# A change to a kernel

A Trainium2 kernel in raw Bass. Each change is traced through the code before it is run; then its result is given, and at the end why.

## The inputs

From the reference program:

~~~python
D_MODEL = 1024
BATCH = 1
SEQ = 2048
DEPTH = 1
CHUNK = 64
QBLOCK = 128
EPS = 1e-6
D_MIX_A = D_MODEL
HGRN_EXPAND = 128
HGRN_HEADS = D_MIX_A // HGRN_EXPAND
HGRN_DK = HGRN_EXPAND
HGRN_DV = D_MIX_A // HGRN_HEADS
D_MIX_B = D_MODEL
SB_HEAD_DIM = 64
SB_HEADS = D_MIX_B // SB_HEAD_DIM
D_MIX = D_MIX_A + D_MIX_B
IN_WIDTHS = (HGRN_HEADS * HGRN_DK, HGRN_HEADS * HGRN_DK, D_MIX_A, D_MIX_A,
             D_MIX_B, D_MIX_B, D_MIX_B, D_MIX_B)
D_IN = sum(IN_WIDTHS)
IN_OFFSETS = tuple(int(v) for v in np.cumsum(IN_WIDTHS)[:-1])
kernel_name = "hybrid_hgrn2_stickbreaking_adaln_trunk"
_drawn_inputs = setup_inputs
def setup_inputs(seed: int = 0) -> dict:
    key = jax.random.key(seed)
    ks = jax.random.split(key, 12)
    f32 = jnp.float32
    x = jax.random.normal(ks[0], (BATCH, SEQ, D_MODEL), f32)
    c = jax.random.normal(ks[1], (BATCH, D_MODEL), f32)
    w_ada = jax.random.normal(ks[2], (DEPTH, D_MODEL, 3 * D_MODEL), f32) * (0.5 * D_MODEL ** -0.5)
    b_ada = jax.random.normal(ks[3], (DEPTH, 3 * D_MODEL), f32) * 0.01
    norm_g = 1.0 + 0.01 * jax.random.normal(ks[4], (DEPTH, D_MODEL), f32)
    w_in = jax.random.normal(ks[5], (DEPTH, D_MODEL, D_IN), f32) * D_MODEL ** -0.5
    lb_logits = jax.random.normal(ks[6], (DEPTH, HGRN_HEADS * HGRN_DK), f32)
    hgrn_norm_g = 1.0 + 0.01 * jax.random.normal(ks[7], (DEPTH, HGRN_DV), f32)
    sb_norm_g = 1.0 + 0.01 * jax.random.normal(ks[8], (DEPTH, SB_HEAD_DIM), f32)
    w_out = jax.random.normal(ks[9], (DEPTH, D_MIX, D_MODEL), f32) * D_MIX ** -0.5
    final_g = 1.0 + 0.01 * jax.random.normal(ks[10], (D_MODEL,), f32)
    return {"x": x, "c": c, "w_ada": w_ada, "b_ada": b_ada, "norm_g": norm_g,
            "w_in": w_in, "lb_logits": lb_logits, "hgrn_norm_g": hgrn_norm_g,
            "sb_norm_g": sb_norm_g, "w_out": w_out, "final_g": final_g}
def setup_inputs(seed=0):
    import zlib
    import numpy as np
    out = dict(_drawn_inputs(seed))
    spreads = {}
    factors = {'b_ada': 7.178, 'norm_g': 8.0, 'hgrn_norm_g': 8.0, 'sb_norm_g': 8.0, 'final_g': 5.845}
    for name, (base, spread) in spreads.items():
        noise = np.random.default_rng([zlib.crc32(name.encode()), seed]).standard_normal(out[name].shape)
        drawn = base * np.exp(spread * noise) if base else spread * noise
        out[name] = __import__('jax').numpy.asarray(drawn.astype(out[name].dtype))
    for name, factor in factors.items():
        out[name] = (out[name] * factor).astype(out[name].dtype)
    return out
~~~

## The kernel

This version passes the check below. Parts that the changes do not touch are left out, as marked.

~~~python
from contextlib import ExitStack
import concourse.bass as bass
from concourse import mybir
F32 = mybir.dt.float32
F32R = mybir.dt.float32r
I32 = mybir.dt.int32
BF16 = mybir.dt.bfloat16
ALU = mybir.AluOpType
ACT = mybir.ActivationFunctionType
AX = mybir.AxisListType
P = 128
D = 1024
SEQ = 2048
KD = D // P
TB = SEQ // P
TG = SEQ // 512
EPS = 1e-6
GH = 8
GD = 128
SH = 16
SD = 64
NHEAD = GH + SH
WC = 256
NCH = 8 * D // WC
CH_T = D // WC
KO = 2 * D // P
NLEV = 8
NPRED = 6
class Mem:
    def __init__(self, nc, stack):
        self.nc, self.stack = nc, stack
    def sb(self, name, shape, dt=F32):
        return self.stack.enter_context(self.nc.sbuf_tensor(name, shape, dt))
    def ps(self, name, shape):
        return self.stack.enter_context(self.nc.psum_tensor(name, shape, F32))
    def sem(self, name):
        return self.stack.enter_context(self.nc.semaphore(name))
def condition(nc, io, keep, h_hi, h_lo):
    with ExitStack() as stack:
        m = Mem(nc, stack)
        AC = 256
# ... lines 42 to 67 left out
        sq_ready = m.sem("sq_ready")
# ... lines 69 to 78 left out
        with nc.Block() as block:
            @block.sync
            def _(sp):
# ... lines 82 to 105 left out
            def _(pe):
                def modulation(n):
# ... lines 108 to 110 left out
                    for k in range(KD):
                        mm = nc.tensor.matmul(mod_ps[n % 2][:, 0:AC], c_act[:, k, :], ada[:, n % 3, k, :],
# ... lines 113 to 117 left out
                for g in range(TG):
                    pe.wait_ge(xn_ready, 4 * (g + 1))
                    for k in range(KD):
# ... lines 121 to 123 left out
                        for b in range(4):
                            mm = nc.tensor.transpose(xt_ps[n % 4][:, b * P:(b + 1) * P],
# ... lines 126 to 129 left out
            def _(act):
# ... lines 131 to 162 left out
            def _(dve):
# ... lines 164 to 228 left out
            def _(pool):
# ... lines 230 to 237 left out
def project(nc, io, keep, h_hi, h_lo, scr):
    with ExitStack() as stack:
# ... lines 240 to 258 left out
        passed = m.sem("w_passed")
# ... lines 260 to 262 left out
        with nc.Block() as block:
            @block.gpsimd
            def _(pool):
# ... lines 266 to 277 left out
            def _(pe):
                nc.tensor.sem_inc(u_ready, 16)
                def tile(c, j, par, feature):
                    pe.wait_ge(u_taken, 8 * c + j + 1)
                    if feature:
                        cg, tp = j // 4, j % 4
                        n = 0
                        for wt, ht in ((w_hi, h_hi), (w_hi, h_lo), (w_lo, h_hi)):
                            for k in range(KD):
                                mm = nc.tensor.matmul(u_ps[j][:, :], wt[:, par, k, cg * P:(cg + 1) * P],
                                                      ht[:, k, tp * 512:(tp + 1) * 512], start=(n == 0), stop=(n == 3 * KD - 1))
                                n += 1
                    else:
                        for b in range(2):
                            tb = 2 * j + b
                            n = 0
                            for wt, ht in ((w_hi, h_hi), (w_hi, h_lo), (w_lo, h_hi)):
                                for k in range(KD):
                                    mm = nc.tensor.matmul(u_ps[j][:, b * WC:(b + 1) * WC], ht[:, k, tb * P:(tb + 1) * P],
# ... lines 297 to 307 left out
            def _(act):
# ... lines 309 to 326 left out
            def _(dve):
                nc.vector.sem_inc(u_taken, 8)
                for t, (name, feature, _) in enumerate(PROJ):
                    with nc.vector.Fori(t * CH_T // 2, (t + 1) * CH_T // 2) as i:
                        for par, j in tiles():
# ... lines 332 to 337 left out
                            elif name == "gf":
                                hd = (i - t * CH_T // 2) * 4 + (par * 2 + j // 4)
# ... lines 340 to 358 left out
            def _(sp):
# ... lines 360 to 395 left out
def hgrn(nc, io, keep, scr, o_scr):
    with ExitStack() as stack:
# ... lines 398 to 401 left out
        val = m.sb("hi", [P, 2, TB, GD])
        gat = m.sb("hg", [P, 2, TB, GD])
# ... lines 404 to 407 left out
        og = m.sb("hog", [P, 2, TB, GD])
        sqr = m.sb("hsqr", [P, 2, 512])
        mask = m.sb("hmask", [P, NPRED, P], I32)
        ps = [[m.ps(f"hps{e}{b}", [P, 512]) for b in range(4)] for e in range(2)]
# ... lines 412 to 415 left out
        val_in = [m.sem(f"val_in{e}") for e in range(2)]
        gat_in = [m.sem(f"gat_in{e}") for e in range(2)]
# ... lines 418 to 422 left out
        sq_ready = m.sem("hsq_ready")
        red_ready = m.sem("hred_ready")
        st_step = m.sem("st_step")
        passed = m.sem("h_passed")
        og_ready = m.sem("og_ready")
        og_stored = [m.sem(f"og_stored{e}") for e in range(2)]
        n_two = GH // 4
# ... lines 430 to 433 left out
        def count(i, u, each, c):
            return i * (2 * each) + (u * each + c)
        def tot_at(e, j):
            if j == 0:
                return f[:, e, :]
            lo = SEQ - (SEQ >> (j - 1))
            return tot[:, e, lo:lo + (SEQ >> j)]
        def level_views(t, e, j, side):
            return t[:, e, :].rearrange("p (b s m) -> p b s m", s=2, m=1 << j)[:, :, side, :]
        def pair_tot(e, j, side):
            nb = SEQ >> (j + 1)
            one = tot_at(e, j).rearrange("p (b s) -> p b s", s=2)[:, :, side]
            return one.unsqueeze(2).to_broadcast([P, nb, 1 << j])
        with nc.Block() as block:
            @block.sync
            def _(sp):
                sp.sem_inc(og_stored[0], 16)
                sp.sem_inc(og_stored[1], 16)
                def load_qkf(i, u, first):
                    for e in range(2):
                        rows = bass.ds(i * (4 * P) + (2 * u + e) * P, P)
                        if u >= 2:
                            sp.wait_ge(mm_ready[e], count(i, u - 2, MB, MB))
                        if first:
                            sp.dma_start(k[:, e, :], scr["gf"][1][rows, :]).then_inc(k_in[e], 16)
                        sp.dma_start(q[:, 2 * (u % 2) + e, :], scr["gq"][0][rows, :]).then_inc(q_in[2 * (u % 2) + e], 16)
                        if e == 0 and not first:
                            sp.wait_ge(q_level, count(i, u - 1, 2 * NLEV, 4))
                            sp.wait_ge(k_level, count(i, u - 1, KL, 2))
                        sp.dma_start(f[:, e, :], scr["gf"][0][rows, :]).then_inc(f_in[e], 16)
                    for e in range(2):
                        if not first:
                            rows = bass.ds(i * (4 * P) + (2 * u + e) * P, P)
                            sp.wait_ge(mm_ready[e], count(i, u - 1, MB, 4 * (T_ + 1)))
                            sp.dma_start(k[:, e, :], scr["gf"][1][rows, :]).then_inc(k_in[e], 16)
                def load_vg(i, u, e, first):
                    cols = bass.ds(i * (4 * GD) + (2 * u + e) * GD, GD)
                    if not first:
                        sp.wait_ge(mm_ready[e], count(i, u - 1, MB, MB))
                    sp.dma_start(val[:, e], scr["gi"][0][:, :, cols].rearrange("b p n -> p b n")).then_inc(val_in[e], 16)
                    if not first:
                        sp.wait_ge(og_ready, count(i, u - 1, 8, 4 * (e + 1)))
                    sp.dma_start(gat[:, e], scr["gg"][0][:, :, cols].rearrange("b p n -> p b n")).then_inc(gat_in[e], 16)
                def store(i, u, e):
                    sp.wait_ge(og_ready, count(i, u, 8, 4 * (e + 1)))
                    cols = bass.ds(i * (4 * GD) + (2 * u + e) * GD, GD)
                    sp.dma_start(o_scr[:, :, cols].rearrange("b p n -> p b n"), og[:, e]).then_inc(og_stored[e], 16)
# ... lines 481 to 493 left out
                for e in range(2):
                    store(n_two - 1, 1, e)
                    sp.wait_ge(og_stored[e], 16 * (2 * n_two + 1))
            @block.tensor
            def _(pe):
                ident = keep["ident"]
                with nc.tensor.Fori(0, n_two) as i:
                    for u in range(2):
                        for s in range(STEPS):
                            for e in range(2):
                                if s == 0:
                                    pe.wait_ge(k_in[e], count(i, u, 16, 16))
                                    pe.wait_ge(q_in[2 * u + e], i * 16 + 16)
                                elif s <= NLEV:
                                    pe.wait_ge(q_level, count(i, u, 2 * NLEV, 2 * (s - 1) + e + 1))
                                    if s >= 2:
                                        pe.wait_ge(k_level, count(i, u, KL, 2 * (s - 2) + e + 1))
                                elif s == DS_:
                                    pe.wait_ge(val_in[e], count(i, u, 16, 16))
                                for b in range(4):
                                    pe.wait_ge(bank_free[e][b], count(i, u, STEPS, s + 1))
                                    for r in range(4):
                                        c = 4 * b + r
                                        out = ps[e][b][:, r * P:(r + 1) * P]
                                        toks = slice(c * P, (c + 1) * P)
                                        if s == NLEV - 1:
                                            half = slice(c * P, c * P + P // 2)
                                            last = slice(c * P + P // 2, (c + 1) * P)
                                            mm = nc.tensor.matmul(out[0:P // 2, P // 2:P], k[:, e, half], q[:, 2 * u + e, last],
                                                                  start=True, stop=True)
                                        elif s < NLEV:
                                            mm = nc.tensor.matmul(out, k[:, e, toks], q[:, 2 * u + e, toks], start=True, stop=True)
                                        elif s == T_:
                                            mm = nc.tensor.transpose(out, k[:, e, toks], ident[:, :])
                                        elif s == DS_:
                                            if c < TB - 1:
                                                mm = nc.tensor.matmul(out, kt[:, e, c, :], val[:, e, c, :], start=True, stop=True)
                                        else:
                                            mm = nc.tensor.matmul(out, sc[:, e, toks], val[:, e, c, :], start=True, stop=(c == 0))
                                            if c > 0:
                                                mm = nc.tensor.matmul(out, q[:, 2 * u + e, toks], state[:, e, c, :], start=False, stop=True)
                                    mm.then_inc(mm_ready[e], 1)
            @block.scalar
            def _(act):
                with nc.scalar.Fori(0, n_two) as i:
                    for u in range(2):
                        for s in (6, 7, T_, O_):
                            for e in range(2):
                                for b in range(4):
                                    act.wait_ge(mm_ready[e], count(i, u, MB, 4 * s + b + 1))
                                    src = ps[e][b][:, :].rearrange("p (c n) -> p c n", c=4)
                                    dst = sc[:, e, b * 512:(b + 1) * 512].rearrange("p (c n) -> p c n", c=4)
                                    if s == 6:
                                        nc.scalar.activation(dst[0:32, :, 32:64], src[0:32, :, 32:64], ACT.Copy)
                                        nc.scalar.activation(dst[64:96, :, 96:128], src[64:96, :, 96:128],
                                                             ACT.Copy).then_inc(bank_free[e][b], 1)
                                    elif s == 7:
                                        nc.scalar.activation(dst[0:64, :, 64:128], src[0:64, :, 64:128],
                                                             ACT.Copy).then_inc(bank_free[e][b], 1)
                                    elif s == T_:
                                        nc.scalar.activation(kt[:, e, 4 * b:4 * b + 4, :], src, ACT.Copy).then_inc(bank_free[e][b], 1)
                                    else:
                                        act.wait_ge(red_ready, count(i, u, 8, 4 * e + b + 1))
                                        nc.scalar.activation(sqr[:, b % 2, :], ps[e][b][:, :], ACT.Square).then_inc(sq_ready, 1)
            @block.gpsimd
            def _(pool):
                with nc.gpsimd.Fori(0, n_two) as i:
                    for u in range(2):
                        for s in range(1, NLEV):
                            for e in range(2):
                                j = s - 1
                                if j == 0:
                                    pool.wait_ge(f_in[e], count(i, u, 16, 16))
                                if j > 0:
                                    pool.wait_ge(k_level, count(i, u, KL, 2 * (s - 2) + e + 1))
                                pool.wait_ge(q_level, count(i, u, 2 * NLEV, 2 * (s - 1) + e + 1))
                                nc.gpsimd.tensor_tensor(tot_at(e, j + 1), tot_at(e, j).rearrange("p (b s) -> p b s", s=2)[:, :, 0],
                                                        tot_at(e, j).rearrange("p (b s) -> p b s", s=2)[:, :, 1], ALU.mult)
                                pool.wait_ge(mm_ready[e], count(i, u, MB, 4 * (s + 1)))
# ... lines 573 to 575 left out
            def _(dve):
# ... lines 577 to 579 left out
                for e in range(2):
                    for b in range(4):
                        nc.vector.sem_inc(bank_free[e][b], 1)
                nc.vector.sem_inc(red_ready, 2)
                dve.wait_ge(mask_in, 16)
                dve.wait_ge(zeroed, 3)
                with nc.vector.Fori(0, n_two) as i:
                    for u in range(2):
                        for s in range(NLEV):
                            for e in range(2):
                                if s < NPRED:
                                    for b in range(4):
                                        dve.wait_ge(mm_ready[e], count(i, u, MB, 4 * s + b + 1))
                                        nc.vector.sem_inc(passed, 1)
                                        dst = sc[:, e, b * 512:(b + 1) * 512].rearrange("p (c n) -> p c n", c=4)
                                        nc.vector.copy_predicated(dst, mask[:, s, :].unsqueeze(1).to_broadcast([P, 4, P]),
                                                                  ps[e][b][:, :].rearrange("p (c n) -> p c n", c=4)).then_inc(bank_free[e][b], 1)
                                else:
                                    dve.wait_ge(mm_ready[e], count(i, u, MB, 4 * (s + 1)))
                                if s == 0:
                                    dve.wait_ge(f_in[e], count(i, u, 16, 16))
                                    nc.vector.tensor_tensor(q[:, 2 * u + e, :], q[:, 2 * u + e, :], f[:, e, :], ALU.mult).then_inc(q_level, 1)
                                else:
                                    j = s - 1
                                    dve.wait_ge(q_level, count(i, u, 2 * NLEV, 2 * (s - 1) + e + 1))
                                    if j > 0:
                                        dve.wait_ge(k_level, count(i, u, KL, 2 * (s - 2) + e + 1))
                                    qq = level_views(q, 2 * u + e, j, 1)
                                    nc.vector.tensor_tensor(qq, qq, pair_tot(e, j, 0), ALU.mult).then_inc(q_level, 1)
                        for e in range(2):
                            decay = tot_at(e, 7)
                            dve.wait_ge(k_level, count(i, u, KL, KL - 1 + e))
                            for c in range(TB - 1):
                                b, r = c // 4, c % 4
                                if r == 0:
                                    dve.wait_ge(mm_ready[e], count(i, u, MB, 4 * DS_ + b + 1))
                                if c > 0:
                                    dve.wait_ge(st_step, count(i, u, 2 * (TB - 1), e * (TB - 1) + c))
                                nc.vector.scalar_tensor_tensor(state[:, e, c + 1, :], state[:, e, c, :], decay[:, c:c + 1],
                                                               ps[e][b][:, r * P:(r + 1) * P], ALU.mult, ALU.add).then_inc(st_step, 1)
                                if r == 3 or c == TB - 2:
                                    dve.wait_ge(st_step, count(i, u, 2 * (TB - 1), e * (TB - 1) + c + 1))
                                    nc.vector.sem_inc(bank_free[e][b], 1)
                        for e in range(2):
                            dve.wait_ge(gat_in[e], count(i, u, 16, 16))
                            dve.wait_ge(og_stored[e], count(i, u, 16, 16))
                            for b in range(4):
                                dve.wait_ge(sq_ready, count(i, u, 8, 4 * e + b + 1))
                                nc.vector.tensor_reduce(keep["stats"][:, bass.ds(i * (4 * TB) + ((2 * u + e) * TB + 4 * b), 4)],
                                                        sqr[:, b % 2, :].rearrange("p (c n) -> p c n", c=4), AX.X,
                                                        ALU.add).then_inc(red_ready, 1)
                                nc.vector.tensor_tensor(og[:, e, 4 * b:4 * b + 4, :], ps[e][b][:, :].rearrange("p (c n) -> p c n", c=4),
                                                        gat[:, e, 4 * b:4 * b + 4, :], ALU.mult).then_inc(og_ready, 1)
                                dve.wait_ge(og_ready, count(i, u, 8, 4 * e + b + 1))
                                nc.vector.sem_inc(bank_free[e][b], 1)
def stick(nc, io, keep, scr, o_scr):
    pieces = []
    for qb in range(TB):
        end = (qb + 1) * P
        cut = 0 if end <= D else (512 if end <= D + 512 else D)
        pieces.append((qb, cut, end - cut))
        if cut:
            pieces.append((qb, 0, cut))
    NP = len(pieces)
    PP = 2 * NP
    parts = [[(lo + a, min(512, width - a)) for a in range(0, width, 512)] for _, lo, width in pieces]
    before = [sum(len(x) for x in parts[:n]) for n in range(NP)]
    NS = sum(len(x) for x in parts)
    SS = 2 * NS
    SCALE = float(SD) ** -0.5
    with ExitStack() as stack:
        m = Mem(nc, stack)
        q = m.sb("aq", [P, 2, SEQ], F32R)
        k_hi = m.sb("ak_hi", [P, 2, SEQ], F32R)
# ... lines 654 to 699 stand in the diff
            with eng.Fori(0, n_it - 1) as i:
                for n in range(LAG_OUT, PP + LAG_OUT):
                    step(i, n, False)
            for n in range(LAG_OUT, PP + LAG_OUT):
                step(n_it - 1, n, True)
        def there(n, last):
            return 0 <= n and not (last and n >= PP)
        with nc.Block() as block:
            @block.sync
            def _(sp):
# ... lines 710 to 716 stand in the diff
                                           (k_hi, 1, scr["sk"][0]), (k_lo, 0, scr["sk"][1]), (k_lo, 1, scr["sk"][1])):
                        sp.dma_start(dst[half * SD:(half + 1) * SD, e, :].bitcast(F32), src[rows, :]).then_inc(qk_in[e], 16)
# ... lines 719 to 725 stand in the diff
                sp.dma_start(never[:, :], io["never"]).then_inc(never_in, 16)
                load(0, 0, True)
                load(0, 1, True)
                with nc.sync.Fori(0, n_it - 1) as j:
                    load(j + 1, 0, False)
                    store(j)
                    load(j + 1, 1, False)
                store(n_it - 1)
# ... lines 734 to 740 stand in the diff
                        if n % NP == 0:
                            pe.wait_ge(qk_in[e], i * 96 + (96 if n < PP else 192))
                        pe.wait_ge(beta_ready, i * PP + (n + 1))
                        for a in range(0, width, 512):
                            wd = min(512, width - a)
                            diag = lo + a + wd == (qb + 1) * P
                            qq = q[:, e, qb * P:(qb + 1) * P]
                            zz = z_ps[n % 2][:, a:a + wd]
                            nc.tensor.matmul(zz, qq, k_hi[:, e, lo + a:lo + a + wd], start=True, stop=False)
                            if diag:
                                nc.tensor.matmul(z_ps[n % 2][:, a + wd - P:a + wd], unit_b[:, :], never_b[:, :],
                                                 start=False, stop=False, skip_group_check=True)
                            mm = nc.tensor.matmul(zz, qq, k_lo[:, e, lo + a:lo + a + wd], start=False, stop=True)
                        mm.then_inc(z_ready, 1)
                    n1 = n - LAG_T
# ... lines 756 to 855 stand in the diff
        m = Mem(nc, stack)
        w_hi = m.sb("wo_hi", [P, KO, D], F32R)
        w_lo = m.sb("wo_lo", [P, KO, D], F32R)
        o = m.sb("o", [P, 2, 2 * D])
        ot_hi = m.sb("ot_hi", [P, 2, 4, 512], F32R)
        ot_lo = m.sb("ot_lo", [P, 2, 4, 512], F32R)
        w_raw = m.sb("wo_raw", [P, 4, D])
        x, gy = w_raw[:, 0:2, :], w_raw[:, 2:4, :]
        g_out = m.sb("g_out", [P, D])
        rv = m.sb("rv", [P, 3, NHEAD * TB])
        fin = m.sb("fin", [P, 5])
        t_ps = [m.ps(f"ot_ps{i}", [P, 512]) for i in range(4)]
        y_ps = [m.ps(f"y_ps{i}", [P, D]) for i in range(2)]
        w_loaded = [m.sem(f"wo_loaded{k}") for k in range(KO)]
        w_high = m.sem("wo_high")
        w_split = m.sem("wo_split")
        g_in = m.sem("g_in")
        o_in = [m.sem(f"o_in{i}") for i in range(2)]
        x_in = [m.sem(f"ox_in{i}") for i in range(2)]
        root_in = m.sem("root_in")
        root_ready = m.sem("oroot_ready")
        r_step = m.sem("r_step")
        on_ready = m.sem("on_ready")
        t_ready = m.sem("ot_ready")
        hi_ready = m.sem("ohi_ready")
        lo_ready = m.sem("olo_ready")
        y_ready = m.sem("y_ready")
        y_taken = m.sem("y_taken")
        y_step = m.sem("y_step")
        sum_ready = m.sem("sum_ready")
        var_ready = m.sem("ovar_ready")
        froot_ready = m.sem("froot_ready")
        out_ready = m.sem("out_ready")
        out_stored = [m.sem(f"out_stored{i}") for i in range(2)]
        YS = 8
        n_loop = TB // 2 - 2
        with nc.Block() as block:
            @block.sync
            def _(sp):
                def load_o(i, t):
                    if t >= 2:
                        sp.wait_ge(t_ready, i * 8 + 4 * (t - 1))
                    sp.dma_start(o[:, t % 2, :], o_scr[bass.ds(i * 2 + t, 1)].rearrange("a p n -> p (a n)")).then_inc(o_in[t % 2], 16)
                def load_x(i, t):
                    if t >= 2:
                        sp.wait_ge(out_stored[t % 2], i * 16 + 16 * (t // 2))
                    sp.dma_start(x[:, t % 2, :], io["x_blocks"][bass.ds(i * 2 + t, 1)].rearrange("a p n -> p (a n)")).then_inc(x_in[t % 2], 16)
                def load_w(k):
                    if k >= 4:
                        sp.wait_ge(w_split, k - 3)
                    sp.dma_start(w_raw[:, k % 4, :], io["w_out"][:, k, :]).then_inc(w_loaded[k], 16)
                def store(i, t):
                    sp.wait_ge(out_ready, i * 2 + (t + 1))
                    sp.dma_start(out[bass.ds(i * 2 + t, 1)].rearrange("a p n -> p (a n)"), x[:, t % 2, :]).then_inc(out_stored[t % 2], 16)
# ... lines 910 to 930 left out
                for e in range(2):
                    sp.wait_ge(out_stored[e], 16 * (TB // 2))
            @block.tensor
            def _(pe):
                def transposes(i, t):
                    pe.wait_ge(on_ready, i * 4 + 2 * (t + 1))
                    for b in range(4):
                        if t >= 1:
                            pe.wait_ge(lo_ready, i * 8 + (4 * (t - 1) + b + 1))
                        for r in range(4):
                            j = 4 * b + r
                            mm = nc.tensor.transpose(t_ps[b][:, r * P:(r + 1) * P], o[:, t % 2, j * P:(j + 1) * P], keep["ident"][:, :])
                        mm.then_inc(t_ready, 1)
                def product(t, k, h, ot, wt, start, stop):
                    return nc.tensor.matmul(y_ps[t % 2][:, h * 512:(h + 1) * 512], ot[:, t % 2, k // 4, (k % 4) * P:(k % 4 + 1) * P],
                                            wt[:, k, h * 512:(h + 1) * 512], start=start, stop=stop)
                def products(i, t):
                    pe.wait_ge(y_taken, i * 2 + (t - 1))
                    for h in range(2):
                        for j, (ot, wt) in enumerate(((ot_hi, w_hi), (ot_lo, w_hi), (ot_hi, w_lo))):
                            for k in range(KO):
                                mm = product(t, k, h, ot, wt, j == 0 and k == 0, j == 2 and k == KO - 1)
                    mm.then_inc(y_ready, 1)
# ... lines 954 to 956 left out
                for k in range(KO):
                    pe.wait_ge(w_split, k + 1)
                    for t in range(2):
                        for h in range(2):
                            product(t, k, h, ot_hi, w_hi, k == 0, False)
                            product(t, k, h, ot_lo, w_hi, False, False)
                            mm = product(t, k, h, ot_hi, w_lo, False, k == KO - 1)
                        if k == KO - 1:
                            mm.then_inc(y_ready, 1)
# ... lines 966 to 972 left out
                pe.wait_ge(lo_ready, 4 * TB)
                products(n_loop, 3)
            @block.scalar
            def _(act):
                act.wait_ge(root_in, 1)
                nc.scalar.activation(rv[:, 1, :], rv[:, 0, :], ACT.Sqrt).then_inc(root_ready, 1)
                def split(i, t):
                    if t >= 2:
                        act.wait_ge(y_ready, i * 2 + (t - 1))
                    for b in range(4):
                        act.wait_ge(t_ready, i * 8 + (4 * t + b + 1))
                        nc.scalar.activation(ot_hi[:, t % 2, b, :], t_ps[b][:, :], ACT.Copy).then_inc(hi_ready, 1)
                def final(i, t):
                    act.wait_ge(y_step, i * (2 * YS) + (t * YS + 3))
                    nc.scalar.activation(gy[:, t % 2, :], x[:, t % 2, :], ACT.Square, accum_out=fin[:, 0:1]).then_inc(sum_ready, 1)
# ... lines 988 to 991 left out
                for k in range(KO):
                    act.wait_ge(w_loaded[k], 16)
                    nc.scalar.activation(w_hi[:, k, :], w_raw[:, k % 4, :], ACT.Copy).then_inc(w_high, 1)
# ... lines 995 to 1005 left out
            def _(dve):
                n_g = GH * TB
                n_all = NHEAD * TB
                var, root, a = (rv[:, j, :] for j in range(3))
                stats = keep["stats"]
                r = keep["stats"][:, :]
                nc.vector.tensor_scalar(rv[:, 0, 0:n_g], stats[:, 0:n_g], 1.0 / GD, EPS, ALU.mult, ALU.add).then_inc(r_step, 1)
                nc.vector.tensor_scalar(rv[:, 0, n_g:n_all], stats[:, n_g:n_all], 1.0 / SD, EPS, ALU.mult, ALU.add).then_inc(root_in, 1)
# ... lines 1014 to 1021 left out
                nc.vector.tensor_scalar(a, a, -0.5, 1.5, ALU.mult, ALU.add).then_inc(r_step, 1)
# ... lines 1023 to 1025 left out
                def head_norm(i, t):
                    dve.wait_ge(o_in[t % 2], i * 16 + 16 * (t // 2 + 1))
                    rr = r.rearrange("p (h t) -> p h t", t=TB)[:, :, bass.ds(i * 2 + t, 1)]
                    for lo, h0, nh, dh in ((0, 0, GH, GD), (D, GH, SH, SD)):
                        v = o[:, t % 2, lo:lo + D].rearrange("p (h n) -> p h n", n=dh)
                        nc.vector.tensor_tensor(v, v, rr[:, h0:h0 + nh, :].to_broadcast([P, nh, dh]), ALU.mult).then_inc(on_ready, 1)
                def split(i, t):
                    for b in range(4):
                        dve.wait_ge(hi_ready, i * 8 + (4 * t + b + 1))
                        nc.vector.tensor_tensor(ot_lo[:, t % 2, b, :], t_ps[b][:, :], ot_hi[:, t % 2, b, :].bitcast(F32),
                                                ALU.subtract).then_inc(lo_ready, 1)
                def final(i, t):
                    e = t % 2
                    at = [i * (2 * YS) + t * YS, 0]
                    def done(ins):
                        at[1] += 1
                        ins.then_inc(y_step, 1)
                        dve.wait_ge(y_step, at[0] + at[1])
                    dve.wait_ge(y_ready, i * 2 + (t + 1))
                    done(nc.vector.tensor_tensor(gy[:, e, 0:512], y_ps[e][:, 0:512], keep["gate"][:, 0:512], ALU.mult))
                    nc.vector.tensor_tensor(gy[:, e, 512:D], y_ps[e][:, 512:D], keep["gate"][:, 512:D], ALU.mult).then_inc(y_taken, 1)
                    dve.wait_ge(y_taken, i * 2 + (t + 1))
                    dve.wait_ge(x_in[e], i * 16 + 16 * (t // 2 + 1))
                    done(nc.vector.tensor_tensor(x[:, e, 0:512], x[:, e, 0:512], gy[:, e, 0:512], ALU.add))
                    done(nc.vector.tensor_tensor(x[:, e, 512:D], x[:, e, 512:D], gy[:, e, 512:D], ALU.add))
                    dve.wait_ge(sum_ready, i * 2 + (t + 1))
                    nc.vector.tensor_scalar(fin[:, 1:2], fin[:, 0:1], 1.0 / D, EPS, ALU.mult, ALU.add).then_inc(var_ready, 1)
# ... lines 1053 to 1056 left out
                    done(nc.vector.tensor_scalar(fin[:, 4:5], fin[:, 4:5], -0.5, 1.5, ALU.mult, ALU.add))
# ... lines 1058 to 1064 left out
                for k in range(KO):
                    dve.wait_ge(w_high, k + 1)
                    nc.vector.tensor_tensor(w_lo[:, k, :], w_raw[:, k % 4, :], w_hi[:, k, :].bitcast(F32),
                                            ALU.subtract).then_inc(w_split, 1)
# ... lines 1069 to 1082 left out
def build(nc, io, out):
    scr = {
        "gq": [nc.dram_tensor("s_gq", (D, SEQ), F32).ap()],
# ... lines 1086 to 1092 left out
    with ExitStack() as stack:
        m = Mem(nc, stack)
        keep = {
            "ident": m.sb("ident", [P, P]),
# ... lines 1097 to 1100 left out
            "stats": m.sb("stats", [P, NHEAD * TB]),
# ... lines 1102 to 1155 left out
~~~

## The check

Each version is built for the chip and then run in the instruction-level simulator with its race detector on. The run must end, and the outputs must be finite and agree with the reference within bounds. A version can fail by a data race, a semaphore race, a deadlock, NaN or inf, wrong values, a read of memory that it has not written, or a refusal by the build. The simulator fills memory that was never written with NaN and refuses most reads of bytes that still belong to an earlier tile.

## Change 1, to the kernel above

~~~diff
--- before.py
+++ after.py
@@ -654,46 +654,77 @@
         k_lo = m.sb("ak_lo", [P, 2, SEQ], F32R)
         val = m.sb("av", [P, 2, TB, SD])
         gat = m.sb("ag", [P, 2, TB, SD])
+        vs = m.sb("vs", [P, 2, TB, 2, SD], F32R)
         beta = m.sb("beta", [P, 4, D])
         left = m.sb("left", [P, 4, D])
         run = m.sb("run", [P, 4, SEQ + 1])
         w = m.sb("w", [P, 4, D])
-        wt = m.sb("wt", [P, 4, 512])
+        wt = m.sb("wt", [P, 4, 4, 2, P], F32R)
+        ot = m.sb("aot", [P, 8, P])
+        o = m.sb("ao", [P, 2, 4 * SD])
+        fold = m.sb("fold", [P, SD])
         og = m.sb("aog", [P, TB, 2, SD])
-        sqr = m.sb("asqr", [P, 2, 512])
+        sqr = m.sb("asqr", [P, 2, 4 * SD])
         unit_b = m.sb("unit_b", [P, P], BF16)
         never_b = m.sb("never_b", [P, P], BF16)
         never = m.sb("never", [P, P])
         z_ps = [m.ps(f"z_ps{i}", [P, D]) for i in range(2)]
         t_ps = [m.ps(f"t_ps{i}", [P, 512]) for i in range(2)]
-        o_ps = [m.ps(f"o_ps{i}", [P, 512]) for i in range(2)]
+        ot_ps = [m.ps(f"aot_ps{i}", [P, 512]) for i in range(2)]
         qk_in = [m.sem(f"aqk_in{e}") for e in range(2)]
         val_in = [m.sem(f"aval_in{e}") for e in range(2)]
         gat_in = [m.sem(f"agat_in{e}") for e in range(2)]
         never_in = m.sem("never_in")
         ones_set = m.sem("ones_set")
-        passed = m.sem("a_passed")
         z_ready = m.sem("z_ready")
+        left_ready = m.sem("left_ready")
         beta_ready = m.sem("beta_ready")
-        left_ready = m.sem("left_ready")
         run_ready = m.sem("run_ready")
         w_ready = m.sem("w_ready")
         t_ready = m.sem("t_ready")
+        wt_high = m.sem("wt_high")
         wt_ready = m.sem("wt_ready")
+        vs_high = m.sem("vs_high")
+        vs_ready = m.sem("vs_ready")
         av_ready = m.sem("av_ready")
+        ot_high = m.sem("aot_high")
+        ot_ready = m.sem("aot_ready")
+        o_ready = m.sem("ao_ready")
+        o_taken = m.sem("o_taken")
         sq_ready = m.sem("asq_ready")
         red_ready = m.sem("ared_ready")
         o_free = m.sem("o_free")
         og_stored = m.sem("aog_stored")
         n_it = SH // 2
-        LAG_T, LAG_AV, LAG_SQ, LAG_OUT = 3, 4, 5, 6
-        half_end = [max(n for n in range(NP) if pieces[n][0] // 8 == h) for h in range(2)]
+        UU = 2 * TB
+        QU = UU // 4
+        LAG_W, LAG_T, LAG_AV, LAG_OT, LAG_O, LAG_SQ, LAG_OUT = 1, 3, 4, 5, 6, 7, 8
         def at(n):
             return (n // NP % 2,) + pieces[n % NP]
         def part_list(n):
             return [(n // NP * NS + before[n % NP] + a,) + x for a, x in enumerate(parts[n % NP])]
-        def half_done(n):
-            return half_end.index(n % NP) if n % NP in half_end else None
+        def unit(n):
+            e, qb, lo, width = at(n)
+            return n // NP * TB + qb if lo == 0 else None
+        def quarter(n):
+            u = unit(n)
+            return u // 4 if u is not None and u % 4 == 3 else None
+        turns = []
+        for n in range(3 * PP):
+            if n >= LAG_T:
+                turns += [("part", a) for a, _, _ in part_list(n - LAG_T)]
+            if n >= LAG_O and quarter(n - LAG_O) is not None:
+                turns.append(("quarter", quarter(n - LAG_O)))
+        def bank(kind, count):
+            return turns.index((kind, count)) % 2
+        def wait_bank(eng, i, kind, count):
+            t = turns.index((kind, count)) - 2
+            if t >= 0:
+                before_kind, a = turns[t]
+                if before_kind == "part":
+                    eng.wait_ge(wt_ready, i * SS + (a + 1))
+                else:
+                    eng.wait_ge(o_taken, i * QU + (a + 1))
         def sweep(eng, step):
             for n in range(LAG_OUT):
                 step(0, n, False)
@@ -710,7 +741,7 @@
                 def load(i, e, first):
                     if not first:
                         sp.wait_ge(av_ready, (i - 1) * PP + NP * (e + 1))
-                        sp.wait_ge(o_free, (i - 1) * 4 + (2 * (e + 1) + 2))
+                        sp.wait_ge(o_free, (i - 1) * QU + (4 * (e + 1) + 2))
                     hd = i * 2 + e
                     rows = bass.ds(hd * SD, SD)
                     for dst, half, src in ((q, 0, scr["sq"][0]), (q, 1, scr["sq"][1]), (k_hi, 0, scr["sk"][0]),
@@ -719,7 +750,7 @@
                     sp.dma_start(val[:, e], scr["sv"][0][:, :, rows].rearrange("b p n -> p b n")).then_inc(val_in[e], 16)
                     sp.dma_start(gat[:, e], scr["sg"][0][:, :, rows].rearrange("b p n -> p b n")).then_inc(gat_in[e], 16)
                 def store(i):
-                    sp.wait_ge(o_free, i * 4 + 6)
+                    sp.wait_ge(o_free, i * QU + (QU + 2))
                     cols = bass.ds(i * (2 * SD) + D, 2 * SD)
                     sp.dma_start(o_scr[:, :, cols].rearrange("b p n -> p b n"), og[:, :].rearrange("p b e n -> p b (e n)")).then_inc(og_stored, 16)
                 sp.sem_inc(og_stored, 16)
@@ -734,7 +765,7 @@
                 sp.wait_ge(og_stored, 16 * n_it + 16)
             @block.tensor
             def _(pe):
-                pe.wait_ge(ones_set, 3)
+                pe.wait_ge(ones_set, 5)
                 def step(i, n, last):
                     if there(n, last):
                         e, qb, lo, width = at(n)
@@ -756,100 +787,138 @@
                     if there(n1, last):
                         pe.wait_ge(w_ready, i * PP + (n1 + 1))
                         for a, key, wd in part_list(n1):
-                            if a >= 2:
-                                pe.wait_ge(wt_ready, i * SS + (a - 1))
+                            wait_bank(pe, i, "part", a)
                             c0 = key - at(n1)[2]
                             for j in range(wd // P):
-                                mm = nc.tensor.transpose(t_ps[a % 2][:, j * P:(j + 1) * P], w[:, n1 % 4, c0 + j * P:c0 + (j + 1) * P],
+                                mm = nc.tensor.transpose(t_ps[bank("part", a)][:, j * P:(j + 1) * P], w[:, n1 % 4, c0 + j * P:c0 + (j + 1) * P],
                                                          keep["ident"][:, :])
                             mm.then_inc(t_ready, 1)
                     n2 = n - LAG_AV
                     if there(n2, last):
                         e, qb, lo, width = at(n2)
-                        if lo + width == (qb + 1) * P and qb % 8 == 0:
-                            pe.wait_ge(o_free, i * 4 + (2 * e + qb // 8 + 1 + (4 if n2 >= PP else 0)))
+                        u = n2 // NP * TB + qb
+                        first = lo + width == (qb + 1) * P
+                        if first:
+                            pe.wait_ge(ot_ready, i * UU + (u + 1))
                         if n2 % NP == 0:
-                            pe.wait_ge(val_in[e], i * 16 + (16 if n2 < PP else 32))
-                        out = o_ps[qb // 8][:, (qb % 8) * SD:(qb % 8 + 1) * SD]
+                            pe.wait_ge(vs_ready, i * 2 + (n2 // NP + 1))
                         for a, key, wd in part_list(n2):
                             pe.wait_ge(wt_ready, i * SS + (a + 1))
                             for j in range(wd // P):
-                                mm = nc.tensor.matmul(out, wt[:, a % 4, j * P:(j + 1) * P], val[:, e, key // P + j, :],
-                                                      start=(lo + width == (qb + 1) * P and key == lo and j == 0),
+                                mm = nc.tensor.matmul(ot_ps[u % 2][:, 0:2 * P], vs[:, e, key // P + j], wt[:, a % 4, j],
+                                                      start=(first and key == lo and j == 0),
                                                       stop=(lo == 0 and key + (j + 1) * P == width))
                         mm.then_inc(av_ready, 1)
+                    n3 = n - LAG_O
+                    if there(n3, last) and quarter(n3) is not None:
+                        qt = quarter(n3)
+                        pe.wait_ge(ot_ready, i * UU + (4 * qt + 4 + 2))
+                        wait_bank(pe, i, "quarter", qt)
+                        for j in range(4):
+                            mm = nc.tensor.matmul(t_ps[bank("quarter", qt)][:, j * SD:(j + 1) * SD], ot[:, (4 * qt + j) % 8, :], fold[:, :],
+                                                  start=True, stop=True)
+                        mm.then_inc(o_ready, 1)
                 sweep(nc.tensor, step)
             @block.scalar
             def _(act):
                 nc.scalar.sem_inc(beta_ready, 2)
                 def step(i, n, last):
                     if there(n, last):
+                        if n % NP == 0:
+                            e = at(n)[0]
+                            act.wait_ge(val_in[e], i * 16 + (16 if n < PP else 32))
+                            nc.scalar.activation(vs[:, e, :, 0, :], val[:, e], ACT.Copy).then_inc(vs_high, 1)
                         width = at(n)[3]
                         act.wait_ge(z_ready, i * PP + (n + 1))
+                        nc.scalar.activation(left[:, n % 4, 0:width], z_ps[n % 2][:, 0:width], ACT.Sigmoid,
+                                             scale=-SCALE).then_inc(left_ready, 1)
                         nc.scalar.activation(beta[:, n % 4, 0:width], z_ps[n % 2][:, 0:width], ACT.Sigmoid,
                                              scale=SCALE).then_inc(beta_ready, 1)
                     n1 = n - LAG_T
                     if there(n1, last):
                         for a, key, wd in part_list(n1):
                             act.wait_ge(t_ready, i * SS + (a + 1))
-                            nc.scalar.activation(wt[:, a % 4, 0:wd], t_ps[a % 2][:, 0:wd], ACT.Copy).then_inc(wt_ready, 1)
-                    n2 = n - LAG_SQ
-                    if there(n2, last) and half_done(n2) is not None:
-                        h, idx = half_done(n2), 2 * (n2 // NP) + half_done(n2)
-                        act.wait_ge(av_ready, i * PP + (n2 + 1))
-                        act.wait_ge(red_ready, i * 4 + (idx + 1))
-                        nc.scalar.activation(sqr[:, h, :], o_ps[h][:, :], ACT.Square).then_inc(sq_ready, 1)
+                            nc.scalar.activation(wt[:, a % 4, 0:wd // P, 0, :], t_ps[bank("part", a)][:, 0:wd].rearrange("p (b n) -> p b n", n=P),
+                                                 ACT.Copy).then_inc(wt_high, 1)
+                    n2 = n - LAG_O
+                    if there(n2, last) and quarter(n2) is not None:
+                        qt = quarter(n2)
+                        act.wait_ge(o_ready, i * QU + (qt + 3))
+                        act.wait_ge(o_free, i * QU + (qt + 1))
+                        nc.scalar.activation(o[:, qt % 2, :], t_ps[bank("quarter", qt)][:, 0:4 * SD], ACT.Copy).then_inc(o_taken, 1)
                 sweep(nc.scalar, step)
             @block.gpsimd
             def _(pool):
                 def step(i, n, last):
-                    if there(n, last):
-                        width = at(n)[3]
-                        pool.wait_ge(beta_ready, i * PP + (n + 1 + 2))
-                        nc.gpsimd.sem_inc(passed, 1)
-                        nc.gpsimd.tensor_scalar(left[:, n % 4, 0:width], beta[:, n % 4, 0:width], -1.0, 1.0,
-                                                ALU.mult, ALU.add).then_inc(left_ready, 1)
+                    n1 = n - LAG_W
+                    if there(n1, last):
+                        e, qb, lo, width = at(n1)
+                        first = SEQ - (qb + 1) * P + lo
+                        pool.wait_ge(run_ready, i * PP + (n1 + 1))
+                        pool.wait_ge(beta_ready, i * PP + (n1 + 3))
+                        nc.gpsimd.tensor_tensor(w[:, n1 % 4, 0:width], beta[:, n1 % 4, 0:width],
+                                                run[:, qb % 4, first + 1:first + width + 1], ALU.mult).then_inc(w_ready, 1)
+                    n2 = n - LAG_SQ
+                    if there(n2, last) and quarter(n2) is not None:
+                        qt, hd = quarter(n2), n2 // NP
+                        e, nxt, b0 = hd % 2, n2 // PP, (qt % 4) * 4
+                        pool.wait_ge(o_taken, i * QU + (qt + 1))
+                        pool.wait_ge(red_ready, i * QU + (qt + 1))
+                        nc.gpsimd.tensor_tensor(sqr[:, qt % 2, :], o[:, qt % 2, :], o[:, qt % 2, :], ALU.mult).then_inc(sq_ready, 1)
+                        if b0 == 0:
+                            pool.wait_ge(gat_in[e], i * 16 + 16 * (nxt + 1))
+                        pool.wait_ge(og_stored, i * 16 + 16 * nxt + 16)
+                        nc.gpsimd.tensor_tensor(og[:, b0:b0 + 4, e, :], o[:, qt % 2, :].rearrange("p (b n) -> p b n", n=SD),
+                                                gat[:, e, b0:b0 + 4, :], ALU.mult).then_inc(o_free, 1)
                 sweep(nc.gpsimd, step)
             @block.vector
             def _(dve):
                 nc.vector.sem_inc(red_ready, 2)
                 nc.vector.sem_inc(o_free, 2)
+                nc.vector.sem_inc(ot_ready, 2)
+                nc.vector.sem_inc(o_ready, 2)
                 nc.vector.memset(run[:, :, SEQ:SEQ + 1], 1.0).then_inc(ones_set, 1)
+                for half in (slice(0, SD), slice(SD, P)):
+                    nc.vector.tensor_copy(fold[half, :], keep["ident"][half, half]).then_inc(ones_set, 1)
                 dve.wait_ge(never_in, 16)
                 nc.vector.tensor_copy(never_b[:, :], never[:, :]).then_inc(ones_set, 1)
                 nc.vector.tensor_copy(unit_b[:, :], keep["ident"][:, :]).then_inc(ones_set, 1)
-                dve.wait_ge(ones_set, 3)
-                def place(n):
-                    e, qb, lo, width = at(n)
-                    return qb % 4, SEQ - (qb + 1) * P + lo, width
+                dve.wait_ge(ones_set, 5)
                 def step(i, n, last):
                     if there(n, last):
-                        u, lo, width = place(n)
+                        e, qb, lo, width = at(n)
+                        first = SEQ - (qb + 1) * P + lo
+                        if n % NP == 0:
+                            dve.wait_ge(vs_high, i * 2 + (n // NP + 1))
+                            nc.vector.tensor_tensor(vs[:, e, :, 1, :], val[:, e], vs[:, e, :, 0, :].bitcast(F32),
+                                                    ALU.subtract).then_inc(vs_ready, 1)
                         dve.wait_ge(left_ready, i * PP + (n + 1))
                         if n > 0:
                             dve.wait_ge(run_ready, i * PP + n)
-                        nc.vector.tensor_tensor_scan(run[:, u, lo:lo + width][:, ::-1], left[:, n % 4, 0:width][:, ::-1],
-                                                     left[:, n % 4, 0:width], run[:, u, lo + width:lo + width + 1],
+                        nc.vector.tensor_tensor_scan(run[:, qb % 4, first:first + width][:, ::-1], left[:, n % 4, 0:width][:, ::-1],
+                                                     left[:, n % 4, 0:width], run[:, qb % 4, first + width:first + width + 1],
                                                      ALU.mult, ALU.bypass).then_inc(run_ready, 1)
-                    n1 = n - 1
+                    n1 = n - LAG_T
                     if there(n1, last):
-                        u, lo, width = place(n1)
-                        if not there(n, last):
-                            dve.wait_ge(run_ready, i * PP + n)
-                        nc.vector.tensor_tensor(w[:, n1 % 4, 0:width], beta[:, n1 % 4, 0:width],
-                                                run[:, u, lo + 1:lo + width + 1], ALU.mult).then_inc(w_ready, 1)
-                    n2 = n - LAG_OUT
-                    if there(n2, last) and half_done(n2) is not None:
-                        h, e, nxt = half_done(n2), n2 // NP % 2, n2 // PP
-                        idx = 2 * (n2 // NP) + h
-                        dve.wait_ge(sq_ready, i * 4 + (idx + 1))
-                        nc.vector.tensor_reduce(keep["stats"][:, bass.ds(i * (2 * TB) + ((GH + e + 2 * nxt) * TB + 8 * h), 8)],
-                                                sqr[:, h, :].rearrange("p (b n) -> p b n", n=SD), AX.X, ALU.add).then_inc(red_ready, 1)
-                        if h == 0:
-                            dve.wait_ge(gat_in[e], i * 16 + 16 * (nxt + 1))
-                        dve.wait_ge(og_stored, i * 16 + 16 * nxt + 16)
-                        nc.vector.tensor_tensor(og[:, 8 * h:8 * h + 8, e, :], o_ps[h][:, :].rearrange("p (b n) -> p b n", n=SD),
-                                                gat[:, e, 8 * h:8 * h + 8, :], ALU.mult).then_inc(o_free, 1)
+                        for a, key, wd in part_list(n1):
+                            dve.wait_ge(wt_high, i * SS + (a + 1))
+                            nc.vector.tensor_tensor(wt[:, a % 4, 0:wd // P, 1, :], t_ps[bank("part", a)][:, 0:wd].rearrange("p (b n) -> p b n", n=P),
+                                                    wt[:, a % 4, 0:wd // P, 0, :].bitcast(F32), ALU.subtract).then_inc(wt_ready, 1)
+                    n2 = n - LAG_OT
+                    if there(n2, last) and unit(n2) is not None:
+                        u = unit(n2)
+                        dve.wait_ge(av_ready, i * PP + (n2 + 1))
+                        if u % 4 == 0:
+                            dve.wait_ge(o_ready, i * QU + (u // 4 + 1))
+                        nc.vector.tensor_copy(ot[:, u % 8, :], ot_ps[u % 2][:, 0:P]).then_inc(ot_high, 1)
+                        dve.wait_ge(ot_high, i * UU + (u + 1))
+                        nc.vector.tensor_tensor(ot[:, u % 8, :], ot_ps[u % 2][:, P:2 * P], ot[:, u % 8, :], ALU.add).then_inc(ot_ready, 1)
+                    n3 = n - LAG_OUT
+                    if there(n3, last) and quarter(n3) is not None:
+                        qt, hd = quarter(n3), n3 // NP
+                        dve.wait_ge(sq_ready, i * QU + (qt + 1))
+                        nc.vector.tensor_reduce(keep["stats"][:, bass.ds(i * (2 * TB) + ((GH + hd) * TB + (qt % 4) * 4), 4)],
+                                                sqr[:, qt % 2, :].rearrange("p (b n) -> p b n", n=SD), AX.X, ALU.add).then_inc(red_ready, 1)
                 sweep(nc.vector, step)
 def output(nc, io, keep, o_scr, out):
     with ExitStack() as stack:
~~~

### Trace

1. The diff, in order.
- Allocations: adds `vs` [P,2,TB,2,SD] F32R, `ot`, `o` and `fold`. `wt` becomes [P,4,4,2,P] F32R, `sqr` shrinks, and `o_ps` becomes `ot_ps`.
- Semaphores and helpers: drops `passed`; adds `wt_high`, `vs_high`, `vs_ready`, `ot_high`, `ot_ready`, `o_ready`, `o_taken`; new lags, `unit`, `quarter`, `turns`, `wait_bank`.
- sync: the `o_free` thresholds now count quarters (QU=8 per iteration).
- tensor: `t_ps` is shared by transposes and fold matmuls; AV writes a transposed result to `ot_ps`.
- scalar: `vs` high half, `left` by Sigmoid with `-SCALE`, `wt` high half, `o` copy.
- gpsimd: `w`, `sqr`, `og`.
- vector: `fold`, `vs` low half, scan, `wt` low half, `ot`, reduce.

2. Space. KiB per partition: q, k_hi, k_lo 48; val, gat 16; vs 16; beta, left 32; run 32.02; w 16; wt 16; ot 4; o 2; og 8; sqr 2; fold, unit_b, never_b 0.75; never 0.5. The sum is about 193.3. The unchanged `output` holds w_hi, w_lo 128, o 16, ot_hi and ot_lo 32, w_raw 16, g_out 4, rv 4.5, about 200.5 beside the same `keep`. The new stage is smaller. PSUM: z_ps takes 4 banks, t_ps 2, ot_ps 2, exactly 8.

3. Counts. qb 0–7 give 8 pieces, qb 8–15 two each: NP=24, PP=48. Parts are 4+8+12+16, so NS=40 and SS=80. PP and SS divide by 4, UU=32 by 8 and QU by 2. A period of `turns` is 80+8=88, which is even, so `bank` parity repeats across `Fori` trips.

4. Arithmetic. The AV matmul takes stationary `vs[:, e, key // P + j]`, [128,2,64], and moving `wt[:, a % 4, j]`, [128,2,128], into 256 columns. Rows 0–63 use v_hi and 64–127 v_lo; columns 0–127 use w_hi and 128–255 w_lo. DVE adds the two column halves, and `fold`, two stacked identities, adds the row halves: out[q,d] is all four products. Does a 3-D operand against a 2-D output build? Element counts agree (128 stationary columns; 256 moving and 256 out, under 512 columns and in one bank). The Trainium skill does not give the builder's shape test, so this remains a small risk. Both halves are written as F32R; `ot` and `fold` are both F32.

5. Is a `t_ps` bank overwritten early? PE issues parts(n-3), then quarter(n-6), exactly the order of `turns`. First trip: turns 0 and 1 occur at n=3 and 4, with no wait. Turn 2 waits `wt_ready` 1. That increment is on DVE's subtract, which follows `wt_high`, so both readers are finished. After a quarter, `o_taken` a+1 covers ACT's only read. In the loop n starts at 8, so no t<2 recurs; at n≥48 indices run on past 80 parts and 8 quarters, matching `i*SS` and `i*QU`. ACT and DVE never read a bank together for one part, because DVE waits `wt_high`.

6. `wt` slots: part a overwrites part a-4. Transposes of piece m are issued after AV of piece m-2. With at most two parts per piece, a-4 belongs to m-2 or earlier, the second part's predecessor included. The Trainium skill's TensorE page states that MATMULs start and complete in program order, so `t_ready` for a implies that read is over.

7. `beta`, `left`, `w`, `run` slots with pool now writing `w`. Pool waits `run_ready` n1+1 and `beta_ready` n1+3 (two seeds). Beta n1 needs `z_ready` n1+1; z(n1) comes on PE after transposes(n1-4), themselves behind `w_ready` n1-3. Hence the old `w` is read, and old `beta` and `run` are consumed, before ACT or DVE rewrites. For `left`, `w_ready` of n-4 implies its scan. qb-4 lies at least four pieces back: qb=8 at piece 8 follows qb=4 at piece 4; head wrap gives seven or more. A second piece scans [first, first+width), while pool's read of the first piece starts one past first+width: disjoint.

8. `z_ps` now has two ACT readers, and only the second frees it. PE's `beta_ready` n+1 means beta(n-2) is done; `left`(n-2) precedes it on ACT. The Trainium skill's PSUM page calls the ScalarE queue strict FIFO, and the earlier read leads on the same queue, so the bank is not reclaimed before it.

9. `vs` and `val`. Does dropping PE's `val_in` wait expose anything? ACT waits `val_in` 16 at n=0 and 24, and `i*16+32` at n=48; DVE's low half waits `vs_high` 1, 2, 3; PE waits `vs_ready`. Reload waits `av_ready` NP*(e+1), which follows all of these reads and all AV uses, so rewriting `vs[e]` is chained through the DMA.

10. `ot_ps`/`ot`. PE's `ot_ready` u+1, with seed 2, means units through u-2 are done: u=0 and 1 pass, u=2 needs unit 0. The copy is followed by `ot_high` u+1 before the add, which reads one PSUM operand. For slot reuse, u=8 waits `o_ready` 3, namely quarter 0. A quarter's `ot_ready` 4qt+6 means four more units done. `fold` is written by two copies counted in `ones_set` 5 (1+2+1+1), which PE awaits before starting. The four fold matmuls start separately in disjoint 64-column slices; bits are cleared, not data.

11. `o`, `sqr`, `og`, `gat`. ACT's `o_free` qt+1 with seed 2 means quarter qt-2 is consumed. The increment sits on the second pool multiply; the square is earlier, and each Q7 core finishes its share of one instruction before the next. `red_ready` qt+1 guards `sqr`. Pool's operands are all SBUF. `gat_in` is awaited at b0=0. Head e is reloaded at `o_free` 4(e+1)+2, and the store waits 10 for eight quarters. Last stats write: hd=1, qt=7, offset (8+1)*16+12, four wide, within its head.

12. Seeds: `o_ready` gets 2 from DVE before PE's first increment, because PE waits a later `ot_ready`. Pool's first `o_free` increment comes after ACT passed its own seed wait. No early increment impersonates another.

13. Deadlock? PE step n needs w(n-3) from pool step n-2, `ot` of n-6 from DVE step n-1, and for a quarter at most DVE's step-n `wt_ready`. DVE's work ahead of that needs only ACT's z(n) and transposes(n-3), already issued by PE. ACT's quarter copy needs PE's step n and old `o_free`. sync issues `load(j+1,0)`, needing only head 0 (pool step 30), before `store(j)`, whose last quarter is piece 47 at pool step 54, inside next head 0. Head 1 is wanted at step 72. The tail runs n to 55, so piece 47 reaches LAG_OUT=8.

14. Weighing. No fault follows. Sigmoid(-x) equals the former 1-beta, and the high and low halves keep precision. The riskiest new access is the shared `t_ps` bank between transposes and folds; `turns` with `wt_ready`/`o_taken` closes it. The 3-D matmul operands are the residual build doubt. The forecast is a pass.

Verdict before the run: it passes the check (chance of passing: 84 in 100).

### Result

The version deadlocked.

~~~text
DeadlockException: Deadlock detected!
simulate(): machine quiescent with 22 timeline(s) still parked — deadlock:
  The program has branches, so an instruction said to be still to come may never run.
  Core 0: PE is stuck at I-11147 (Matmult, kernel.py:818): wt_ready (Sem179) is 640 and must be >= 642. Everything found on this core that adds to it has run; DVE I-13956 (TensorTensor, kernel.py:905) is the last in program order.
  Core 0: ACT is stuck at I-12111 (EventSemaphore, just before kernel.py:848): ao_ready (Sem185) is 65 and must be >= 66. PE I-11150 (Matmult, kernel.py:818) would add 1, but comes 3 instructions after I-11147, where PE is stuck.
  Core 0: DVE is stuck at I-13966 (TensorReduce, kernel.py:920): asq_ready (Sem187) is 63 and must be >= 64. PL I-12615 (TensorTensor, kernel.py:867) would add 1, but comes 1 instruction after I-12614, where PL is stuck.
  Core 0: SP is stuck at I-8627 (DMACopy, kernel.py:755): o_free (Sem189) is 65 and must be >= 66. PL I-12617 (TensorTensor, kernel.py:871) would add 1, but comes 2 in
~~~

## Trying a fix

PE is stuck in the fold matmuls with `wt_ready` at 640, which is 8 trips times SS=80, while 642 is asked for. Quarter 7 ends in piece 47, so it is issued at n=53. `turns` still lists parts 80, 81 and 82 (pieces 48 to 50) before it, and `wait_bank` looks two turns back, at part 81: 7*80+82=642. In the tail `there(n1, last)` skips those parts, so nothing supplies the count. ACT, DVE and SP wait behind that quarter; the message is cut inside the SP line. The line of the change is `eng.wait_ge(wt_ready, i * SS + (a + 1))`. The bank's real previous occupant is part 79, four turns back. The wait must stop at SS, only when `last`: earlier trips do run parts 80 to 82.

~~~diff
--- before.py
+++ after.py
@@ -718,10 +718,10 @@
         def bank(kind, count):
             return turns.index((kind, count)) % 2
-        def wait_bank(eng, i, kind, count):
+        def wait_bank(eng, i, kind, count, last):
             t = turns.index((kind, count)) - 2
             if t >= 0:
                 before_kind, a = turns[t]
                 if before_kind == "part":
-                    eng.wait_ge(wt_ready, i * SS + (a + 1))
+                    eng.wait_ge(wt_ready, i * SS + (min(a + 1, SS) if last else a + 1))
                 else:
                     eng.wait_ge(o_taken, i * QU + (a + 1))
@@ -788,5 +788,5 @@
                         pe.wait_ge(w_ready, i * PP + (n1 + 1))
                         for a, key, wd in part_list(n1):
-                            wait_bank(pe, i, "part", a)
+                            wait_bank(pe, i, "part", a, last)
                             c0 = key - at(n1)[2]
                             for j in range(wd // P):
@@ -814,5 +814,5 @@
                         qt = quarter(n3)
                         pe.wait_ge(ot_ready, i * UU + (4 * qt + 4 + 2))
-                        wait_bank(pe, i, "quarter", qt)
+                        wait_bank(pe, i, "quarter", qt, last)
                         for j in range(4):
                             mm = nc.tensor.matmul(t_ps[bank("quarter", qt)][:, j * SD:(j + 1) * SD], ot[:, (4 * qt + j) % 8, :], fold[:, :],
~~~

At n=53 of the tail PE now waits for 640, reached at DVE step 50, so both readers of part 79 are finished before the bank is overwritten. Bank parity stays, since t-4 and t share a bank. Quarter 7 then releases `o_ready` 66, the pool steps, the last reduce and the store. Other tail counts match their totals: `ot_ready` asks 34 per trip against 32 plus seeds. What remains is a race or value error. Chance of passing: 89 in 100.

The patched version passed the check.

The run confirms that the unmet count was the fault and that the whole check now passes; the patched version was not run on a chip. The patch cures it. In the tail the cap changes only quarter 7's wait, to 640, exactly part 79's count, so no overlap or part of the change is lost. The `o_taken` branch needs no cap: quarter 8 first enters `turns` at n = 57, past the tail.

## Why change 1 failed

The deciding rule is in the code: a threshold may not exceed what the issued instructions add, and `turns`, built for `range(3 * PP)`, does not know about `last`. Before the change, PE's bank wait `i * SS + (a - 1)` named an older part of the same stream, so it always asked for an increment that ran. A chip would stall too (not run): the Trainium skill's hang page gives unsatisfiable semaphore waits as a usual cause.

The trace in hindsight. Step 5 went wrong. It noted that at n≥48 indices "run on past 80 parts and 8 quarters, matching `i*SS` and `i*QU`". That holds in the `Fori` trips, where the next iteration's parts really run. It was not checked against `step(n_it - 1, n, True)`.

Step 13 repeated the gap. It said a quarter needs "at most DVE's step-n `wt_ready`", took that increment to exist, and closed the tail with "piece 47 reaches LAG_OUT=8" without running PE's wait at n = 53. Step 14's "No fault follows", and its claim that `turns` with `wt_ready`/`o_taken` "closes" the shared bank, rest on these two steps and fall with them.

The printed code was enough: the guard `return 0 <= n and not (last and n >= PP)`, set beside the entries of `turns` just before that quarter, shows a wait above the semaphore's final total. The parity count of step 3 and the space sum of step 2 recount correctly. Step 7 has a smaller slip with no effect on the result: "head wrap gives seven or more" is false, since qb=3 at piece 27 follows qb=15 at piece 23, four back, which its "at least four" still covers.

To carry over. When a software-pipelined kernel takes wait thresholds from a static schedule shared by all trips, run the drained last trip by hand: check that each awaited entry is still issued under the `last` guard, and compare the threshold with the semaphore's final total.
